# A change to a kernel

A Trainium2 kernel in Tile. Each change is traced through the code before it is run; then its result is given, and at the end why.

## The inputs

From the reference program:

~~~python
D_MODEL = 1024
BATCH = 1
SEQ = 512
DEPTH = 2
DEC_BATCH = 8
DEC_SEQ = 1
PAST_LEN = 2048
PAGE_SIZE = 128
HEAD_DIM = 64
D_MIX = D_MODEL
H_FOX = 6
H_NSA = 6
KV_NSA = 2
G_NSA = H_NSA // KV_NSA
POOL_WINDOWS = (2, 4, 8, 16)
N_POOL_GROUPS = len(POOL_WINDOWS)
C_POOL = D_MIX - (H_FOX + H_NSA) * HEAD_DIM
POOL_GW = C_POOL // N_POOL_GROUPS
POOL_STATE = max(POOL_WINDOWS) - 1
ROT_DIM = HEAD_DIM // 4
ROPE_THETA = 500000.0
Q_BLOCK = 128
CMP_BLOCK = 64
SEL_BLOCK = CMP_BLOCK
TOPK_BLOCKS = 8
WINDOW = 512
D_FF = 4 * D_MODEL
EPS = 1e-6
NEG = -1e30
FORCE = 1e4
SCALE = HEAD_DIM ** -0.5
_IN_SIZES = (H_FOX * HEAD_DIM, H_FOX * HEAD_DIM, H_FOX * HEAD_DIM, H_FOX,
             H_NSA * HEAD_DIM,
             KV_NSA * HEAD_DIM, KV_NSA * HEAD_DIM, KV_NSA * HEAD_DIM,
             KV_NSA * HEAD_DIM, KV_NSA * HEAD_DIM, KV_NSA * HEAD_DIM,
             3 * H_NSA,
             C_POOL)
N_IN = sum(_IN_SIZES)
kernel_name = 'hybrid_fox_nsa_pool_decoder'
~~~

The reference program's inputs, by name, type and shape:

~~~text
x_prompt: float32 [1, 512, 1024]
x_sample: float32 [8, 1, 1024]
cache_fox_kv: float32 [2, 160, 128, 2, 6, 64]
cache_fox_logf: float32 [2, 160, 128, 6]
cache_nsa_kv: float32 [2, 160, 128, 4, 2, 64]
cache_nsa_win: float32 [2, 8, 512, 2, 2, 64]
state_pool: float32 [2, 8, 15, 256]
page_table: int32 [8, 16]
c_prompt: float32 [1, 1024]
c_sample: float32 [8, 1024]
w_ada: float32 [2, 1024, 6144]
b_ada: float32 [2, 6144]
norm_g: float32 [2, 4, 1024]
w_in: float32 [2, 1024, 2584]
b_fox_f: float32 [2, 6]
w_out: float32 [2, 1024, 1024]
w_pool: float32 [2, 4, 64, 64]
pool_scale: float32 [2, 256]
w_ff1: float32 [2, 1024, 4096]
w_ff2: float32 [2, 4096, 1024]
~~~

## The kernel

This version passes the check below. Parts that the changes do not touch are left out, as marked.

~~~python
import math
from contextlib import ExitStack, nullcontext
import numpy as np
import concourse.bass as bass
import concourse.tile as tile
from concourse import mybir
from concourse._compat import with_exitstack
F32 = mybir.dt.float32
F32R = mybir.dt.float32r
BF = mybir.dt.bfloat16
I32 = mybir.dt.int32
AF = mybir.ActivationFunctionType
# ... lines 13 to 18 stand in the diff
W_G, W_F, W_N, W_S = 120, 40, 65, 70
H2 = 260
BIG = 1e30
EPS = 1e-6
WINS = (2, 4, 8, 16)
COL = dict(fq=0, fk=384, fv=768, ff=1152, nq=1158, kc=1542, vc=1670, ks=1798, vs=1926, kw=2054, vw=2182,
           ng=2310, u=2328)
def constants():
    p = np.arange(128)
    c = {}
    c["ident"] = np.eye(128)
    c["tri"] = (p[:, None] <= p[None, :]) * 1.0
    c["stri"] = (p[:, None] > p[None, :]) * 1.0
    c["ones"] = np.ones((128, 128))
    pos = np.concatenate([np.arange(T), np.full(NS, 2048)]).astype(np.float32)
    inv = (np.float32(500000.0) ** (-np.arange(0, 16, 2, dtype=np.float32) / np.float32(16))).astype(np.float32)
    ang = (pos[None, :] * inv[:, None]).astype(np.float32)
    cos, sin = np.cos(ang), np.sin(ang)
    rc, rs = np.ones((128, NT), np.float32), np.zeros((128, NT), np.float32)
    for h in (0, 64):
# ... lines 39 to 80 left out
    off, cols, at = {}, [], 0
    for k, v in c.items():
# ... lines 83 to 89 left out
class Chain:
    def __init__(self, gen, total, ahead=None):
        self.gen, self.total, self.vt, self.done, self.blocked = gen, float(total), 0.0, False, False
        self.ahead = ahead
    def step(self):
# ... lines 95 to 97 left out
        except StopIteration:
            self.done = True
# ... lines 100 to 104 left out
def merge(chains):
    floor = 0.0
    while True:
        live = [c for c in chains if not c.done]
# ... lines 109 to 111 left out
        for c in sorted(live, key=lambda c: c.vt):
            if c.blocked:
                c.vt = max(c.vt, floor)
            if c.step():
                c.blocked = False
                floor = max(floor, min([x.vt for x in live if not x.done and not x.blocked], default=floor))
# ... lines 118 to 122 left out
def trunk(ctx: ExitStack, tc: tile.TileContext, x_prompt, x_sample, cache_fox_kv, cache_fox_logf, cache_nsa_kv,
          cache_nsa_win, state_pool, page_table, c_prompt, c_sample, w_ada, b_ada, norm_g, w_in, b_fox_f, w_out,
# ... lines 125 to 128 left out
    V, S, G, PE = nc.vector, nc.scalar, nc.gpsimd, nc.tensor
    nlayers = L
    def HP():
        return tc.high_priority(offset=AHEAD)
    cp = ctx.enter_context(tc.tile_pool(name="cp", bufs=1))
    big = ctx.enter_context(tc.tile_pool(name="big", bufs=1))
    wk = ctx.enter_context(tc.tile_pool(name="wk", bufs=2))
    pp = ctx.enter_context(tc.tile_pool(name="pp", bufs=1, space=PSUM))
    dr = ctx.enter_context(tc.tile_pool(name="dr", bufs=1, space=bass.MemoryType.DRAM))
    pass
    cst = cp.tile([128, CST.shape[1]], F32, name="cst")
    nc.sync.dma_start(cst, cst_in)
    def C(name, rows=slice(0, 128)):
        a, n = COFF[name]
        return cst[rows, a:a + n]
    ident, ones = C("ident"), C("ones")
    def t520(name):
        return wk.tile([128, NT], F32, name=name, tag="t520", bufs=4)
    banks = dict(g=2, s=2, o=1, v=1, n=1, x=1)
    def ps(name, tag="g"):
        return pp.tile([128, 512], F32, name=name, tag=tag, bufs=banks[tag])
    def acp(out, in_, scale=1.0):
        return S.activation(out, in_, AF.Copy, scale=scale)
    def ring(name, shape=(128, 1536), dt=F32):
        return big.tile(list(shape), dt, name=name, tag="ring", bufs=RING)
    identb = cp.tile([128, 128], BF, name="identb")
    V.tensor_copy(identb, ident)
    cmb = cp.tile([128, 128], BF, name="cmb")
    cm = ring("cm", (128, 128))
    nc.sync.dma_start(cm, cm_in)
    V.tensor_copy(cmb, cm)
    qz = {}
    for e in range(2):
        for i in range(2):
            qz[e, i] = cp.tile([128, 512], F32, name=f"qz{e}{i}")
            G.memset(qz[e, i], 0.0)
    qz_n = [0, 0]
    def next_qz(e):
        qz_n[e] += 1
        return qz[e, qz_n[e] % 2]
    pads = [cp.tile([128, 8, 32], F32, name=f"pads{u}") for u in range(4)]
    for u in range(4):
        V.memset(pads[u], 0.0)
    qc = cp.tile([128, 64], F32, name="qc")
    V.memset(qc, 0.0)
    kb = cp.tile([128, 3, 32], F32, name="kb")
    V.memset(kb, 0.0)
    vx = cp.tile([128, 3, 96], F32, name="vx")
# ... lines 177 to 182 stand in the diff
    V.memset(rows, 0.0)
    nc.sync.dma_start(rows[0:96, 0, :], b_ada.rearrange("l (m c) -> (l m) c", c=128))
    nc.sync.dma_start(rows[0:64, 1, :], norm_g.rearrange("l n (m c) -> (l n m) c", c=128))
    nc.sync.dma_start(rows[64:68, 1, :], pool_scale.rearrange("l (m c) -> (l m) c", c=128))
    p = ps("prow")
    for i in range(2):
        PE.transpose(p[:, i * 128:(i + 1) * 128], rows[:, i, :], ident)
    bT = cp.tile([128, 96], F32, name="bT")
    gT = cp.tile([128, 68], F32, name="gT")
    V.tensor_copy(bT, p[:, 0:96])
    V.tensor_copy(gT, p[:, 128:196])
    bfx = cp.tile([128, 2, 6], F32, name="bfx")
    nc.sync.dma_start(bfx.rearrange("p l h -> p (l h)"), bass.AP(tensor=b_fox_f.tensor, offset=b_fox_f.offset,
                                                               ap=[[0, 128], [1, 12]]))
    pt = page_table
    pgi = ring("pgi", (128, 8, 16), I32)
    nc.sync.dma_start(pgi.rearrange("p b g -> p (b g)"), bass.AP(tensor=pt.tensor, offset=pt.offset,
                                                              ap=[[0, 128], [1, 128]]))
    pgs = cp.tile([128, 8], I32, name="pgs")
    for b in range(8):
        nc.sync.dma_start(pgs[:, b:b + 1], bass.AP(tensor=pt.tensor, offset=pt.offset + 16 * b, ap=[[1, 16], [0, 8], [1, 1]]))
    pg2 = cp.tile([16, 16], I32, name="pg2")
    for k in range(2):
        nc.sync.dma_start(pg2[k * 8:(k + 1) * 8, :], pt)
    pgsf = cp.tile([128, 8], F32, name="pgsf")
    V.tensor_copy(pgsf, pgs)
    idxc = cp.tile([128, 2, 8, 16], I32, name="idxc")
    idxf = cp.tile([128, 2, 8, 8], I32, name="idxf")
    idxl = cp.tile([128, 2, 8], I32, name="idxl")
# ... lines 212 to 223 left out
    base = cp.tile([16, 32], F32, name="base")
    V.tensor_copy(base.rearrange("p (g i) -> p g i", i=2), pg2[:, :, None].to_broadcast([16, 16, 2]))
    V.tensor_scalar(base, base, 256.0, None, op0=OP.mult)
    V.tensor_tensor(base, base, C("jb", slice(0, 16)), op=OP.add)
# ... lines 228 to 230 left out
    def gather(out, view, idx):
        G.indirect_dma_start(out=out, out_offset=None, in_=view,
                             in_offset=bass.IndirectOffsetOnAxis(ap=idx, axis=0))
    items = []
    def win_items(l):
        out = [("win", l, "fg", [(0, COL["ff"], 6), (6, COL["ng"], 18)])]
        order = [("fq", 0), ("fq", 1), ("fq", 2), ("fk", 0), ("fv", 0), ("fk", 1), ("fv", 1), ("fk", 2), ("fv", 2),
                 ("nq", 0), ("nq", 1), ("nq", 2)]
        for n, t in order:
            out.append(("win", l, (n, t), [(0, COL[n] + 128 * t, 128)]))
        for n in ("ks", "vs", "kw", "vw", "kc", "vc"):
            out.append(("win", l, (n, 0), [(0, COL[n], 128)]))
        for t in range(2):
            out.append(("win", l, ("u", t), [(0, COL["u"] + 128 * t, 128)]))
        return out
    def ada_items(l, pn):
        return [("ada", l, pn, k) for k in range(KT)]
    def spread(main, extra):
        out, n = [], len(main)
        for i, m in enumerate(main):
            out.append(m)
            out += extra[len(extra) * i // n:len(extra) * (i + 1) // n]
        return out
    for l in range(nlayers):
        if l == 0:
            items += ada_items(0, 0) + ada_items(0, 1)
# ... lines 257 to 263 stand in the diff
        if l + 1 < nlayers:
            ffs = spread(ffs, sum([ada_items(l + 1, q) for q in range(6)], []))
        items += ffs
    ws = dict(d=0, s=0, raw={}, hi={}, lo={})
    def w_dma(i):
# ... lines 269 to 277 stand in the diff
                src = w_in[l]
                if a == "fg":
                    G.memset(raw[hk], 0.0)
                parts = b
            elif kind == "wout":
                src, parts = w_out[l], [(0, a * 128, 128)]
            elif kind == "ff1":
                src, parts = w_ff1[l], [(0, a[0] * 1024 + a[1] * 128, 128)]
            else:
                src, parts = w_ff2[l, a[0] * 1024:(a[0] + 1) * 1024], [(0, a[1] * 128, 128)]
            src = src.rearrange("(k p) c -> p k c", p=128)
            for dc, sc, n in parts:
# ... lines 290 to 296 stand in the diff
            hi = big.tile([128, 4, 128], F32R, name="wh", tag="wh", bufs=WH)
            lo = big.tile([128, 4, 128], F32R, name="wl", tag="wl", bufs=WH)
            acp(hi, raw)
            V.tensor_tensor(lo, raw, hi.bitcast(F32), op=OP.subtract)
            his.append(hi)
            los.append(lo)
        ws["hi"][i], ws["lo"][i] = his, los
    def w_need(i):
        while ws["s"] <= min(i + 1, len(items) - 1):
            while ws["d"] <= min(ws["s"] + 1, len(items) - 1):
                w_dma(ws["d"])
                ws["d"] += 1
            w_split(ws["s"])
            ws["s"] += 1
# ... lines 311 to 325 stand in the diff
            acp(sb, acc[:, 0:256])
# ... lines 327 to 337 stand in the diff
            cur["i"] += 1
        i = cur["i"]
        cur["i"] += 1
        it = items[i]
# ... lines 342 to 354 stand in the diff
        while cur["i"] < len(items) and items[cur["i"]][0] == "ada":
            do_ada(cur["i"])
            cur["i"] += 1
    def xy(name):
        return big.tile([128, 8, NT], F32, name=name, tag="xy", bufs=2)
    ctok = ring("ctok", (9, 1024))
    nc.sync.dma_start(ctok[0:1, :], c_prompt)
    nc.sync.dma_start(ctok[1:9, :], c_sample)
    V.memset(cT, 0.0)
    p = ps("pc")
    for k in range(8):
        PE.transpose(p[:, k * 16:k * 16 + 9], ctok[:, k * 128:(k + 1) * 128], ident[0:9, 0:9])
    craw = p[:, 0:128].rearrange("p (k t) -> p k t", t=16)[:, :, 0:9]
    ce = wk.tile([128, 8, 9], F32, name="ce", tag="sc", bufs=1)
    S.activation(ce, craw, AF.Exp, scale=-1.0)
    V.tensor_scalar(ce, ce, 1.0, None, op0=OP.add)
    V.reciprocal(ce, ce)
    V.tensor_tensor(cT[:, :, 0:9], ce, craw, op=OP.mult)
    xtok = xy("xtok")
    xt = xtok.rearrange("p k t -> p (k t)")[:, 0:4096].rearrange("p (b d) -> p b d", b=4)
# ... lines 375 to 378 left out
    for k in range(8):
# ... lines 380 to 382 left out
        (acp if k % 2 else V.tensor_copy)(X[:, k, 0:512], p)
# ... lines 384 to 387 left out
    def rstd(ph, ln_next):
        rs = t520("rs")
        for hf in range(2):
            S.activation(rs[:, hf * H2:(hf + 1) * H2], ph[hf][:, 0:H2], AF.Ln, bias=C("eps"), scale=1.0 / D)
        after = S.activation(rs, rs, AF.Exp, scale=-0.5)
# ... lines 393 to 395 left out
    def ln_table(after):
        with tc.issue_after(after.ins):
            S.preload_act_table(AF.Ln)
    def new_act():
        return (big.tile([128, 8, NT], F32R, name="ah", tag="ah", bufs=1),
                big.tile([128, 8, NT], F32R, name="al", tag="al", bufs=1))
    def pre_norm(l, X, gi, sp, bp, fresh=None):
# ... lines 403 to 405 left out
        V.scalar_tensor_tensor(sc, m[:, sp * 8:sp * 8 + 8, :], 1.0, gT[:, go:go + 8, None].to_broadcast([128, 8, 9]),
# ... lines 407 to 409 left out
        for k in range(8):
            if fresh:
                fresh(k)
            sq = t520("sq")
            S.activation(sq, X[:, k, :], AF.Square)
            for hf in range(2):
                PE.matmul(ph[hf][:, 0:H2], ones, sq[:, hf * H2:(hf + 1) * H2], start=k == 0, stop=k == 7)
        rs = rstd(ph, gi == 2)
        hi, lo = new_act()
        for k in range(8):
            t = t520("nt")
            V.tensor_tensor(t[:, 0:512], X[:, k, 0:512], rs[:, 0:512], op=OP.mult)
            S.activation(t[:, 0:512], t[:, 0:512], AF.Identity, bias=sh[:, k, 0:1], scale=sc[:, k, 0:1])
            acp(hi[:, k, 0:512], t[:, 0:512])
            (G if k in (1, 4, 7) else V).tensor_tensor(lo[:, k, 0:512], t[:, 0:512], hi[:, k, 0:512].bitcast(F32), op=OP.subtract)
            if k == 0:
                ts = wk.tile([128, 8, 8], F32, name="ts", bufs=1)
                V.tensor_tensor(ts, X[:, :, 512:520], rs[:, None, 512:520].to_broadcast([128, 8, 8]), op=OP.mult)
                V.tensor_tensor(ts, ts, sc[:, :, 1:9], op=OP.mult)
                V.tensor_tensor(ts, ts, sh[:, :, 1:9], op=OP.add)
                V.tensor_copy(hi[:, :, 512:520], ts)
                V.tensor_tensor(lo[:, :, 512:520], ts, hi[:, :, 512:520].bitcast(F32), op=OP.subtract)
        return hi, lo
    def gates_of(l, gi, gp):
        gg = wk.tile([128, 8, 9], F32, name="gg", bufs=1)
        go = l * 32 + gi * 8
        V.tensor_tensor(gg, mod[l][:, gp * 8:gp * 8 + 8, :], gT[:, go:go + 8, None].to_broadcast([128, 8, 9]), op=OP.mult)
        return gg
    def post_norm(X, O, acc, last=False):
        ph = [ps("pn0"), ps("pn1")]
        for hf in range(2):
            PE.matmul(ph[hf][:, 0:H2], ones, acc[:, hf * H2:(hf + 1) * H2], start=True, stop=True)
        rs = rstd(ph, not last)
        def fresh(k):
            E = G if k in (2, 5) else V
# ... lines 445 to 464 stand in the diff
    def pre_chain(l):
        lf = wk.tile([128, 8, 16, 6], F32, name="lf", tag="prod", bufs=1)
        for b in range(8):
            gather(lf[:, b].rearrange("p r h -> p (r h)"), lfv, idxl[:, l, b:b + 1])
        yield
        bi = wk.tile([128, 8, 16, 6], F32, name="bi", bufs=1)
        V.memset(bi[:, :, 15, :], 0.0)
        for r in range(14, -1, -1):
            V.tensor_tensor(bi[:, :, r, :], bi[:, :, r + 1, :], lf[:, :, r + 1, :], op=OP.add)
        tt = wk.tile([128, 8, 6], F32, name="tt", bufs=1)
        V.tensor_tensor(tt, bi[:, :, 0, :], lf[:, :, 0, :], op=OP.add)
        p = ps("ptt", "v")
        PE.matmul(p[:, 0:48], C("stri"), tt.rearrange("p b h -> p (b h)"), start=True, stop=True)
        V.tensor_tensor(bi, bi, p[:, 0:48].rearrange("p (b h) -> p b h", b=8)[:, :, None, :].to_broadcast([128, 8, 16, 6]),
                        op=OP.add)
        pre[l]["bi"] = bi
        yield
        kvc = []
        for g in range(2):
            acc = ps("pvc", "o")
            for a in range(16):
                for c in range(4):
# ... lines 487 to 490 left out
                    PE.matmul(acc[c * 32:(c + 1) * 32, 0:256], C("avg")[:, 30 - 2 * a:62 - 2 * a], x, start=a == 0, stop=a == 15)
                yield
            x = wk.tile([128, 256], F32, name="kvc", bufs=2)
            acp(x, acc[:, 0:256])
            kvc.append(x)
        p = ps("pkc", "o")
        for g in range(2):
            PE.transpose(p[:, g * 128:(g + 1) * 128], kvc[g][:, 0:128], ident)
        kct = wk.tile([128, 256], F32, name="kct", bufs=1)
        acp(kct, p[:, 0:256])
        pre[l]["kvc"], pre[l]["kct"] = kvc, kct
    ZI = {}
    for t in range(3):
        for j, n in enumerate(("fq", "fk", "fv", "nq")):
            ZI[n, t] = 3 * j + t
    for j, n in enumerate(("kc", "vc", "ks", "vs", "kw", "vw")):
        ZI[n, 0] = 12 + j
    ZI["u", 0], ZI["u", 1] = 18, 19
    ZN = {("nq", 0): 0, ("nq", 1): 1, ("nq", 2): 2, ("ks", 0): 3, ("kw", 0): 4, ("fk", 0): 5, ("fk", 1): 6, ("fk", 2): 7}
    VZ = {("f", 0): 3, ("f", 1): 4, ("f", 2): 5, "ks": 6, "kw": 7}
    shuf = list(range(8, 16)) + list(range(0, 8)) + list(range(16, 32))
    def mixer(l, hi, lo):
        st = {}
        ready = set()
        mhi, mlo = (lambda k: hi[:, k, :]), (lambda k: lo[:, k, :])
# ... lines 516 to 522 stand in the diff
                out = wk.tile([128, 4, 128], F32, name="ktok", tag="ktok", bufs=1)
            else:
                out = wz[:, VZ[key], 0:512].rearrange("p (b c) -> p b c", b=4)
                kvt[key] = out
            p = ps("ptk", "s")
            for b in range(4):
                PE.transpose(p[:, b * 128:(b + 1) * 128], src[:, b * 128:(b + 1) * 128], ident)
            (acp if eng else V.tensor_copy)(out, p.rearrange("p (b c) -> p b c", b=4))
            return out
        def evac(it, hf, acc):
            n = it[2]
            a, b = (0, 260) if hf == 0 else (260, 512)
            w = b - a
            if n == "fg":
                if hf == 0:
                    st["fgT"] = t520("fgT")[0:24, :]
                acp(st["fgT"][:, hf * H2:(hf + 1) * H2], acc[0:24, 0:H2])
                return
            nm, t = n
            z = zs[:, ZI[n], :]
            if nm == "fq":
                if hf == 0:
                    foxT[n] = wz[:, t, :]
                acp(foxT[n][:, a:b], acc[:, 0:w], scale=0.125)
                if hf:
                    V.tensor_scalar(z, acc[:, w:H2], 0.125, None, op0=OP.mult)
            elif nm in ("fk", "fv", "vc", "vs", "vw"):
                if hf == 0:
                    foxT[n] = zn[:, ZN[n], :] if nm == "fk" else t520("zT")
                (acp if nm != "fk" else V.tensor_copy)(foxT[n][:, a:b], acc[:, 0:w])
                if hf:
                    V.tensor_copy(z, acc[:, w:H2])
            elif nm == "u":
                if hf == 0:
                    uT[t] = t520("uT")
                acp(uT[t][:, hf * H2:(hf + 1) * H2], acc[:, 0:H2])
                if hf:
                    V.tensor_copy(z, acc[:, w:H2])
            else:
                if hf == 0:
                    foxT[n] = t520("zr")
                acp(foxT[n][:, hf * H2:(hf + 1) * H2], acc[:, 0:H2], scale=0.125 if nm == "nq" else 1.0)
        def rope(n):
            z = foxT.pop(n)
            o = zn[:, ZN[n], :] if n in ZN else t520("kc")
# ... lines 568 to 573 left out
        def gates():
# ... lines 575 to 584 left out
            V.tensor_tensor(x[:, 0], tg[:, :, 0:6], bfx[:, l, None, :].to_broadcast([128, 5, 6]), op=OP.add)
            V.scalar_tensor_tensor(x[:, 1], x[:, 0], -1.0, x[:, 0], op0=OP.mult, op1=OP.max)
            V.tensor_scalar(x[:, 0], x[:, 0], 0.0, None, op0=OP.min)
            S.activation(x[:, 1], x[:, 1], AF.Exp, scale=-1.0)
            S.activation(tg[:, :, 6:24], tg[:, :, 6:24], AF.Exp, scale=-1.0)
# ... lines 590 to 594 left out
            S.activation(x[:, 2], x[:, 2], AF.Ln)
# ... lines 596 to 617 left out
            V.tensor_tensor(dg, tg[0:8, 4, None, :].to_broadcast([8, 8, 24]),
                            ident[0:8, 0:8, None].to_broadcast([8, 8, 24]), op=OP.mult)
# ... lines 620 to 624 left out
        def gemm_chain():
# ... lines 626 to 630 left out
            for _ in range(21):
                next_gemm("win", mhi, mlo, evac)
                n = items[cur["i"] - 1][2]
# ... lines 634 to 639 left out
                cs = slice(t * 128, t * 128 + 128)
# ... lines 641 to 644 left out
                elif nm in ("kc", "vc", "ks", "vs"):
                    j = ("kc", "vc", "ks", "vs").index(nm)
                    nc.sync.dma_start(nkv[:, :, j, :], tok_major(foxT[n], j % 2, "ks" if nm == "vs" else None))
                    if j < 2:
                        V.tensor_reduce(km[:, j], foxT[n][:, 0:512].rearrange("p (n r) -> p n r", r=64), axis=AX, op=OP.add)
# ... lines 650 to 654 left out
            drain_ada()
            ready.add("g_done")
        def att(i, qzs, kT, nck, vs, gate, ot, first, last):
# ... lines 658 to 660 left out
            for e in range(2):
# ... lines 662 to 664 left out
                P = wk.tile([128, NT], F32, name="P", tag="P", bufs=3)
                if nck is not None:
# ... lines 667 to 669 left out
                    src = P
                else:
                    V.tensor_reduce(st4[:, e, 0:1], sp[:, 0:n], axis=AX, op=OP.max, negate=True)
                    src = sp
                S.activation(P[:, 0:n], src[:, 0:n], AF.Exp, bias=st4[:, e, 0:1], accum_out=st4[:, e, 1:2])
# ... lines 675 to 677 left out
                acp(P[:, 0:n], P[:, 0:n], scale=st4[:, e, 2:3])
# ... lines 679 to 681 left out
            for e in range(2):
# ... lines 683 to 685 left out
                PT = wk.tile([128, NT], F32, name="PT", tag="PT", bufs=2)
                acp(PT[:, 0:n], tp[:, 0:n])
                PTs.append(PT)
            yield 2 * (i + 1) * 0.109
            for j in range(i + 1):
                for e in range(2):
                    PE.matmul(ot[e * 64:(e + 1) * 64, i * 128:(i + 1) * 128], vs[e](j), PTs[e][:, j * 128:(j + 1) * 128],
                              start=first and j == 0, stop=last and j == i, skip_group_check=not first)
            yield (i + 1) * 0.27
        def fox_prompt():
            for t in range(3):
# ... lines 697 to 699 left out
                for e in range(2):
                    p = ps("pnck", "s")
                    for b in range(4):
                        PE.transpose(p[:, b * 128:(b + 1) * 128],
                                     st["nck"][:, b, 2 * t + e:2 * t + e + 1].to_broadcast([128, 128]), ident)
                    x = wk.tile([128, 512], F32, name="nckb", tag="nckb", bufs=2)
                    acp(x, p)
                    nck.append(x)
                qzs = []
                for e in range(2):
                    q, r = next_qz(e), slice(e * 64, e * 64 + 64)
                    (acp if e else V.tensor_copy)(q[r, :], foxT["fq", t][r, 0:512])
# ... lines 712 to 718 left out
                acp(wz[:, t, 0:512], ot)
                ready.add(("cat", t))
        def put(k, src, a, b):
            hi2, lo2 = st["A"]
            acp(hi2[:, k, a:b], src)
            V.tensor_tensor(lo2[:, k, a:b], src, hi2[:, k, a:b].bitcast(F32), op=OP.subtract)
        def nsa_prompt():
# ... lines 726 to 729 left out
            for t in range(3):
                for e in range(2):
                    kv = (2 * t + e) // 3
                    r, s = slice(e * 64, e * 64 + 64), slice(kv * 64, kv * 64 + 64)
# ... lines 734 to 736 left out
            for t in range(3):
                PE.matmul(sc[t * 32:(t + 1) * 32, :], kb[:, t, :], zn[:, t, 0:512], start=True, stop=True)
            scs = wz[0:96, 5, 0:512]
            acp(scs, sc[0:96, :])
# ... lines 741 to 744 left out
            acp(vb, p[0:96, 0:384].rearrange("p (t c) -> p t c", t=3))
# ... lines 746 to 751 left out
            cn = C("cn").rearrange("p (b n) -> p b n", b=4)[:, :, None, :].to_broadcast([128, 4, 6, 8])
            cv = C("cv").rearrange("p (b n) -> p b n", b=4)[:, :, None, :].to_broadcast([128, 4, 6, 8])
            V.tensor_tensor(pc, sv, cn, op=OP.add)
            cs = wk.tile([128, 2, 4, 6], F32, name="cs", bufs=1)
            V.tensor_reduce(cs[:, 0], pc, axis=AX, op=OP.max)
            V.tensor_tensor(pc, pc, cs[:, 0, :, :, None].to_broadcast([128, 4, 6, 8]), op=OP.subtract)
            S.activation(pc, pc, AF.Exp)
            V.tensor_reduce(cs[:, 1], pc, axis=AX, op=OP.add)
# ... lines 760 to 763 left out
            V.tensor_tensor(pc, pc, cs[:, 1, :, :, None].to_broadcast([128, 4, 6, 8]), op=OP.mult)
# ... lines 765 to 768 left out
            acp(pct, p[0:96, :])
            yield 0.5
            for t in range(3):
                qzs, vss, vws = [], [], []
                for e in range(2):
                    kv = (2 * t + e) // 3
                    q = next_qz(kv)
                    (acp if e else V.tensor_copy)(q[kv * 64:kv * 64 + 64, :], zn[e * 64:e * 64 + 64, t, 0:512])
# ... lines 777 to 782 left out
                for i in range(4):
                    gs = [tg[:, i, 6 + (2 * t + e) * 3 + 1:6 + (2 * t + e) * 3 + 2] for e in range(2)]
                    gw = [tg[:, i, 6 + (2 * t + e) * 3 + 2:6 + (2 * t + e) * 3 + 3] for e in range(2)]
                    yield from att(i, qzs, zn[:, ZN["ks", 0], :], None, vss, gs, ot, False, False)
                    yield from att(i, qzs, zn[:, ZN["kw", 0], :], None, vws, gw, ot, False, True)
                acp(zn[:, t, 0:512], ot)
                ready.add(("cat", 3 + t))
        def pool_chain():
# ... lines 791 to 794 left out
            for g in range(4):
                r = slice((g % 2) * 64, (g % 2) * 64 + 64)
# ... lines 797 to 799 left out
            for t in range(2):
                PE.matmul(pst[:, t * 16:(t + 1) * 16], stt[:, t * 128:(t + 1) * 128],
                          C("psel", slice(0, 120))[:, t * 16:(t + 1) * 16], start=True, stop=True)
# ... lines 803 to 808 left out
            acp(pls, ptl[:, 0:256])
            nc.sync.dma_start(pool_p[l, 0], pls[113:128, :])
            yield 0.9
            hi64 = slice(64, 128)
            for t in range(2):
# ... lines 814 to 816 left out
                d = t520("pd")
                for s in range(nst + 1):
                    w = 1 << s
                    last = s == nst
                    r = hi64 if last else slice(0, 128)
                    o = zn[:, 5 + s % 2, 0:512]
                    V.tensor_copy(o[r, 0:w], cur_t[r, 0:w])
                    V.tensor_tensor(o[r, w:512], cur_t[r, w:512], cur_t[r, 0:512 - w], op=OP.add)
                    for rr, want in ((slice(0, 64), nst - 1), (hi64, nst)):
                        if s == want:
                            V.tensor_scalar(d[rr, 0:512], o[rr, :], C("pw")[rr, t:t + 1], None, op0=OP.mult)
                            V.tensor_tensor(d[rr, 0:16], o[rr, 0:16], C("pc")[rr, t * 16:(t + 1) * 16], op=OP.mult)
                    cur_t = o
                for e in range(2):
                    r = slice(e * 64, e * 64 + 64)
                    V.tensor_tensor(d[r, 512:520], ss[r, t, e], u[r, 512:520], op=OP.add)
                V.tensor_scalar(d[:, 512:520], d[:, 512:520], C("pw")[:, t:t + 1], None, op0=OP.mult)
                V.tensor_tensor(d, d, u, op=OP.subtract)
                for hf in range(2):
                    p = ps("ppo")
# ... lines 837 to 842 stand in the diff
            while "fox_s" not in ready:
                yield None
            st["A"] = new_act()
            for k in (0, 1, 2, 6, 7, 3, 4, 5):
# ... lines 847 to 853 stand in the diff
        def to_tok(names, dst, tag):
            for a in range(0, len(names), 4):
                part = names[a:a + 4]
                p = ps("ptt", tag)
                for j, n in enumerate(part):
                    PE.transpose(p[0:8, j * 128:(j + 1) * 128], zs[:, ZI[n], :], ident)
                acp(dst[:, a * 128:(a + len(part)) * 128], p[0:8, 0:len(part) * 128])
        ztok = wk.tile([128, 1152], F32, name="ztok", bufs=1)
        def weigh(S4, P, nh, nm, lsum):
            k = S4.shape[1]
            mx = wk.tile([128, 6], F32, name="mx", bufs=4)
            V.tensor_reduce(mx[:, 0:nh], S4.rearrange("p k x -> p x k"), axis=AX, op=OP.max)
            p = ps("pmx", "x")
            PE.transpose(p[0:nh, 0:128], mx[:, 0:nh], ident)
            V.tensor_reduce(nm, p[0:nh, 0:128], axis=AX, op=OP.max, negate=True)
            PE.matmul(p[:, 128:128 + nh], nm.to_broadcast([nh, 128]), ident[0:nh, 0:nh], start=True, stop=True)
            V.tensor_tensor(S4, S4, p[:, None, 128:128 + nh].to_broadcast([128, k, nh]), op=OP.add)
            S.activation(P, S4.rearrange("p k (f h) -> p (k f) h", h=3), AF.Exp)
            V.tensor_reduce(lsum.rearrange("p (f h) -> p f h", h=3), P.rearrange("p (k f) h -> p f h k", k=k),
                            axis=AX, op=OP.add)
# ... lines 874 to 877 left out
        def load_win(b):
            w = ring("wt")[:, 0:1024]
            src = cache_nsa_win[l, b].rearrange("r s k d -> r (s k d)")
            for p0, np_, ln in ((0, 112, 1024), (112, 15, 1024), (127, 1, 768)):
                nc.sync.dma_start(w[p0:p0 + np_, 0:ln], bass.AP(tensor=src.tensor, offset=src.offset + (4 * p0 + 1) * 256,
# ... lines 883 to 908 left out
        def load_q(i):
            if i < 16:
                qb[i] = wk.tile([128, 384], F32, name="qb", bufs=2)
                src = qscr[l][i % 8:i % 8 + 1, i // 8 * 384:i // 8 * 384 + 384]
                nc.sync.dma_start(qb[i], src.to_broadcast([128, 384]))
        def fox_sample():
# ... lines 915 to 921 left out
            for n in range(32):
                b, j = divmod(n, 4)
                if j == 0:
                    load_q(b + 1)
                    acc = ps("pvf", "v")
# ... lines 927 to 931 left out
                for i, x in enumerate(xs):
                    kk = x[:, :, 0:384]
                    (G if i == 0 else V).tensor_tensor(kk, kk, qb[b][:, None, :].to_broadcast([128, 2, 384]), op=OP.mult)
                    V.tensor_reduce(S4[:, 2 * i:2 * i + 2], kk.rearrange("p r (h d) -> p r h d", d=64), axis=AX, op=OP.add)
# ... lines 936 to 938 left out
                for r in range(4):
                    for f in range(2):
                        c = (r % 2) * 2 + f
                        PE.matmul(acc[c * 32:(c + 1) * 32, 0:192], pads[j][:, 2 * r + f, :],
# ... lines 943 to 945 left out
                if j == 3:
                    accm[b] = wk.tile([128, 192], F32, name="accm", bufs=3)
                    acp(accm[b], acc[:, 0:192])
# ... lines 949 to 954 left out
        def fox_tok():
# ... lines 956 to 961 left out
            for e in range(2):
                r = slice(e * 64, e * 64 + 64)
# ... lines 964 to 972 left out
        def fox_final(g, nmS, lS, accm):
            bs = slice(2 * g, 2 * g + 2)
# ... lines 975 to 977 left out
            V.tensor_tensor(nd, nmS.rearrange("h b j -> h (b j)")[:, :, None].to_broadcast([6, 8, 6]),
                            ident[0:6, None, 0:6].to_broadcast([6, 8, 6]), op=OP.mult)
# ... lines 980 to 984 left out
            V.tensor_reduce(M[:, 0], mS.rearrange("p b j h -> p b h j"), axis=AX, op=OP.max)
            V.tensor_tensor(M[:, 0], M[:, 0], sn[:, bs], op=OP.max)
            w = wk.tile([128, 2, 4, 6], F32, name="fw", bufs=1)
            V.tensor_tensor(w, mS, M[:, 0, :, None, :].to_broadcast([128, 2, 4, 6]), op=OP.subtract)
            V.tensor_tensor(M[:, 1], sn[:, bs], M[:, 0], op=OP.subtract)
            S.activation(w, w, AF.Exp)
            S.activation(M[:, 1], M[:, 1], AF.Exp)
            wl = wk.tile([128, 2, 4, 6], F32, name="fwl", bufs=1)
            V.tensor_tensor(wl, w, p[:, 0:48].rearrange("p (b j h) -> p b j h", b=2, j=4), op=OP.mult)
            V.tensor_reduce(M[:, 2], wl.rearrange("p b j h -> p b h j"), axis=AX, op=OP.add)
# ... lines 995 to 997 left out
            V.tensor_tensor(w, w, M[:, 2, :, None, :].to_broadcast([128, 2, 4, 6]), op=OP.mult)
            wv = w.rearrange("p b j h -> p b (j h)")
            V.tensor_tensor(wv, wv, C("rsel")[:, None, :].to_broadcast([128, 2, 24]), op=OP.mult)
            wh = wk.tile([128, 2, 6], F32, name="wh6", bufs=1)
            V.tensor_reduce(wh, w.rearrange("p b j h -> p b h j"), axis=AX, op=OP.add)
# ... lines 1003 to 1008 left out
            for e in range(2):
                r = slice(e * 64, e * 64 + 64)
                V.tensor_tensor(vn[r], zs[r, 6:9, bs], M[r, 1].rearrange("p b (t e) -> p e t b", e=2)[:, e], op=OP.mult)
            V.tensor_tensor(cats[:, 0:3, bs], vn, p[:, 0:6].rearrange("p (t c) -> p t c", t=3), op=OP.add)
        def nsa_sample():
# ... lines 1014 to 1026 left out
            V.tensor_tensor(sc, p[0:64, 0:256], C("cd", slice(0, 64)), op=OP.add)
            V.tensor_reduce(sm[:, 0:1], sc, axis=AX, op=OP.max, negate=True)
            S.activation(sc, sc, AF.Exp, bias=sm[:, 0:1], accum_out=sm[:, 1:2])
# ... lines 1030 to 1033 left out
            PE.matmul(p[0:16, 0:256], C("g16", slice(0, 64)), sc, start=True, stop=True)
            imp = wk.tile([16, 32], F32, name="imp", bufs=1)
            V.tensor_reduce(imp, p[0:16, 0:256].rearrange("p (b n) -> p n b", b=8), axis=AX, op=OP.add)
# ... lines 1037 to 1040 left out
            acp(pt_, p[:, 0:128].rearrange("p (g c) -> p g c", g=2))
# ... lines 1042 to 1049 left out
            on = wk.tile([128, 2, 8, 3], F32, name="on", bufs=1)
# ... lines 1051 to 1054 left out
            jj = C("jj", slice(0, 16))
            rr = wk.tile([16, 2, 30, 30], BF, name="rr", tag="prod", bufs=1)
            r1, r2 = rr[:, 0], rr[:, 1]
            si, sj = s[:, None, :].to_broadcast([16, 30, 30]), s[:, :, None].to_broadcast([16, 30, 30])
            V.tensor_tensor(r1, jj[:, None, :].to_broadcast([16, 30, 30]), jj[:, :, None].to_broadcast([16, 30, 30]), op=OP.is_lt)
# ... lines 1060 to 1064 left out
            V.tensor_reduce(rk, r1, axis=AX, op=OP.add)
            oh = wk.tile([16, 5, 30], F32, name="oh", tag="dgx", bufs=1)
            V.tensor_tensor(oh, rk[:, None, :].to_broadcast([16, 5, 30]), jj[:, 0:5, None].to_broadcast([16, 5, 30]), op=OP.is_equal)
            V.tensor_tensor(oh, oh, base[:, None, 1:31].to_broadcast([16, 5, 30]), op=OP.mult)
            sb = wk.tile([16, 8], F32, name="sb", bufs=1)
            V.tensor_reduce(sb[:, 1:6], oh, axis=AX, op=OP.add)
            V.tensor_copy(sb[:, 0:1], base[:, 0:1])
            V.tensor_copy(sb[:, 6:8], base[:, 31:32].to_broadcast([16, 2]))
            V.tensor_scalar(sb, sb, float(l * NPOOL * 256), None, op0=OP.add)
            dg = wk.tile([16, 16, 8], F32, name="dgs", tag="dgx", bufs=1)
            V.tensor_tensor(dg, sb[:, None, :].to_broadcast([16, 16, 8]), ident[0:16, 0:16, None].to_broadcast([16, 16, 8]), op=OP.mult)
            dv = dg.rearrange("p c (t e) -> p e (c t)", e=2)
            p = ps("pix", "n")
            for e in range(2):
                PE.matmul(p[:, 0:64], C("e01", slice(0, 16))[:, e * 128:(e + 1) * 128], dv[:, e], start=e == 0, stop=e == 1)
# ... lines 1080 to 1090 left out
        def key_sample():
# ... lines 1092 to 1096 left out
            acc = {}
            for b in range(8):
                v = b % 4
                load_q(9 + b)
                for c, nm in ((0, "w"), (1, "s")):
                    if v == 0:
                        acc[c] = ps("pv" + nm, "vn"[c])
                    xs = take() * 2 if c == 0 else take(2)
                    for kv in range(2):
# ... lines 1106 to 1110 left out
                        (G if kv == 0 and c == 0 else V).tensor_tensor(
                            pr, K[:, :, None, :].to_broadcast([128, 4, 3, 64]),
                            q[:, None, :, :].to_broadcast([128, 4, 3, 64]), op=OP.mult)
                        V.tensor_reduce(S4, pr, axis=AX, op=OP.add)
                        if c == 1:
                            V.tensor_tensor(S4, S4, C("smask")[:, :, None].to_broadcast([128, 4, 3]), op=OP.add)
                        hs = slice(kv * 3, kv * 3 + 3)
# ... lines 1118 to 1120 left out
                        for j in range(4):
                            PE.matmul(acc[c][j * 32:(j + 1) * 32, kv * 64:kv * 64 + 64], pads[v][:, 4 * kv + j, :],
# ... lines 1123 to 1125 left out
                    if v == 3:
                        aw = wk.tile([128, 128], F32, name="aw", bufs=4)
                        acp(aw, acc[c][:, 0:128])
# ... lines 1129 to 1142 left out
                tm = wk.tile([128, 2, 8, 3], F32, name="tm", bufs=2)
                V.tensor_tensor(tm, po[:, 0:64].rearrange("p (k x) -> p k x", k=2)[:, :, 0:24].rearrange("p k (b g) -> p k b g", g=3),
                                cf[:, c].rearrange("p b (k g) -> p k b g", k=2), op=OP.mult)
                V.tensor_tensor(on, on, tm, op=OP.add)
            for h in range(6):
                kv, g = divmod(h, 3)
                r = slice((h % 2) * 64, (h % 2) * 64 + 64)
                V.tensor_copy(cats[r, 3 + h // 2, :], on[r, kv, :, g])
            yield 2.0
            ready.add("nsa_s")
        def stream():
            yield from fox_sample()
            yield from key_sample()
        def u_sample():
            while ("u", 1) not in ready:
                yield None
            ztu = ztok[64:72, 0:256]
            to_tok([("u", 0), ("u", 1)], ztu, "n")
            nc.sync.dma_start(pool_s[l][:, 14, :], ztu)
            yield 0.3
# ... lines 1163 to 1169 stand in the diff
        if l == 0:
            w_need(0)
            drain_ada()
            for _ in pre_chain(0):
                pass
            hl = pre_norm(l, X, 0, 1, 0)
        nc.sync.dma_start(xscr[l], X.rearrange("p k t -> p (k t)"))
        hi, lo = mixer(l, *hl)
        O = xy("O")
        X = xy("X")
        nc.sync.dma_start(X.rearrange("p k t -> p (k t)"), xscr[l])
# ... lines 1181 to 1189 stand in the diff
        for q in range(4):
            A = []
            for j in range(4):
                x = ring("a2", (128, 3, NT), F32R)
                A += [x[:, i, :] for i in range(3)]
            A += [wk.tile([128, NT], F32R, name="a2p", tag="P", bufs=3) for j in range(3)]
            A += [wk.tile([128, NT], F32R, name="a2q", tag="PT", bufs=2)]
            if q == 3:
                acc = t520("sqa")
                gg = gates_of(l, 3, 5)
            def ev1(it, hf, ps_):
                m = it[2][1]
                if hf == 0:
                    st1[m] = t520("rl")
                r = st1[m]
                S.activation(r[:, hf * H2:(hf + 1) * H2], ps_[:, 0:H2], AF.Relu)
                if hf:
                    S.activation(r, r, AF.Square)
                    V.tensor_copy(A[2 * m], r)
                    V.tensor_tensor(A[2 * m + 1], r, A[2 * m].bitcast(F32), op=OP.subtract)
            st1 = {}
            for m in range(8):
                next_gemm("ff1", lambda k: hi[:, k, :], lambda k: lo[:, k, :], ev1)
                next(fill, None)
            def ev2(it, hf, ps_):
                m = it[2][1]
                s = slice(hf * H2, (hf + 1) * H2)
                if q == 0:
                    acp(F[:, m, s], ps_[:, 0:H2])
# ... lines 1219 to 1225 stand in the diff
        for _ in fill:
            pass
        drain_ada()
        fresh = post_norm(X, F, acc, l + 1 == nlayers)
        if l + 1 < nlayers:
            hl = pre_norm(l + 1, X, 0, 1, 0, fresh)
        else:
            for k in range(8):
                fresh(k)
    Y = xy("Y")
    yt = Y.rearrange("p k t -> p (k t)")[:, 0:4096].rearrange("p (b d) -> p b d", b=4)
    for b in range(4):
        for hk in range(2):
            p = ps("py")
            for k in range(4):
                PE.transpose(p[:, k * 128:(k + 1) * 128], X[:, hk * 4 + k, b * 128:(b + 1) * 128], ident)
            (acp if hk else V.tensor_copy)(yt[:, b, hk * 512:(hk + 1) * 512], p)
        nc.sync.dma_start(y_p[0].rearrange("(b p) d -> p b d", p=128)[:, b, :], yt[:, b, :])
    ys = ring("ys", (8, 1024))
    for hk in range(2):
        p = ps("py")
        for k in range(4):
            PE.transpose(p[0:8, k * 128:(k + 1) * 128], X[:, hk * 4 + k, 512:520], ident)
        acp(ys[:, hk * 512:(hk + 1) * 512], p[0:8, :])
    nc.sync.dma_start(y_s.rearrange("b o d -> (b o) d"), ys)
_INS = ['x_prompt', 'x_sample', 'cache_fox_kv', 'cache_fox_logf', 'cache_nsa_kv', 'cache_nsa_win', 'state_pool',
        'page_table', 'c_prompt', 'c_sample', 'w_ada', 'b_ada', 'norm_g', 'w_in', 'b_fox_f', 'w_out', 'w_pool',
# ... lines 1253 to 1257 left out
def kernel(**inputs):
# ... lines 1259 to 1264 left out
    for name in _INS:
        a = np.ascontiguousarray(inputs[name])
        arrays[f"in_{name}_dram"] = a
        args.append(nc.dram_tensor(f"in_{name}_dram", a.shape, _mybir.dt.from_np(a.dtype), kind="ExternalInput").ap())
    arrays["in_cst_dram"] = CST
    args.append(nc.dram_tensor("in_cst_dram", CST.shape, F32, kind="ExternalInput").ap())
    arrays["in_cm_dram"] = CM
    args.append(nc.dram_tensor("in_cm_dram", CM.shape, F32, kind="ExternalInput").ap())
    for i, (shape, dtype) in enumerate(_OUTS):
        dt = _mybir.dt.from_np(np.dtype(dtype))
        args.append(nc.dram_tensor(f"out_{i}_dram", shape, dt, kind="ExternalOutput").ap())
# ... lines 1276 to 1279 left out
~~~

## The check

Each version is built for the chip and then run in the instruction-level simulator with its race detector on. The run must end, and the outputs must be finite and agree with the reference within bounds. A version can fail by a data race, a semaphore race, a deadlock, NaN or inf, wrong values, a read of memory that it has not written, or a refusal by the build. The simulator fills memory that was never written with NaN and refuses most reads of bytes that still belong to an earlier tile. Tile gives a tile its slot at its first write; tiles of one tag take their slots in the order in which the code first writes them, while other ready work may be reordered; a deadlock over slots is found when the kernel is built.

## Change 1, to the kernel above

~~~diff
--- before.py
+++ after.py
@@ -13,6 +13,7 @@
 OP = mybir.AluOpType
 AX = mybir.AxisListType.X
 PSUM = bass.MemoryType.PSUM
+ROWS = ("ada", "row")
 L, D, T, NS, NT, DFF, NPG, NPOOL = 2, 1024, 512, 8, 520, 4096, 16, 160
 KT = D // 128
 AHEAD, RING, WR, WH = 300, 5, 4, 3
@@ -177,6 +178,8 @@
     V.memset(vx, 0.0)
     pcp = cp.tile([128, 4, 6, 16], F32, name="pcp")
     V.memset(pcp, 0.0)
+    catp = cp.tile([128, 8, 32], F32, name="catp")
+    V.memset(catp, 0.0)
     wpb = cp.tile([128, 2, 128], F32, name="wpb")
     V.memset(wpb, 0.0)
     rows = ring("rows", (128, 2, 128))
@@ -257,7 +260,8 @@
             items += spread(win_items(0), sum([ada_items(0, q) for q in range(2, 6)], []))
         else:
             items += win_items(l)
-        ffs = [("wout", l, m, None) for m in range(8)]
+        items += [("wout", l, m, None) for m in range(8)] + [("row", l, 0, k) for k in range(KT)]
+        ffs = []
         for q in range(4):
             ffs += [("ff1", l, (q, m), None) for m in range(8)]
             ffs += [("ff2", l, (q, m), None) for m in range(8)]
@@ -269,9 +273,10 @@
         kind, l, a, b = items[i]
         raw = [big.tile([128, 4, 128], F32, name="wr", tag="wr", bufs=WR) for _ in range(2)]
         for hk in range(2):
-            if kind == "ada":
+            if kind in ROWS:
                 nc.sync.dma_start(raw[hk].rearrange("p k c -> p (k c)"),
-                                  w_ada[l, b * 128:(b + 1) * 128, a * 1024 + hk * 512:a * 1024 + hk * 512 + 512])
+                                  (w_ada if kind == "ada" else w_out)[l, b * 128:(b + 1) * 128,
+                                                                      a * 1024 + hk * 512:a * 1024 + hk * 512 + 512])
                 continue
             ks = slice(hk * 4, hk * 4 + 4)
             if kind == "win":
@@ -290,7 +295,7 @@
                 nc.sync.dma_start(raw[hk][:, :, dc:dc + n], src[:, ks, sc:sc + n])
         ws["raw"][i] = raw
     def w_split(i):
-        if items[i][0] == "ada":
+        if items[i][0] in ROWS:
             return
         his, los = [], []
         for raw in ws["raw"].pop(i):
@@ -311,15 +316,15 @@
     mod = [cp.tile([128, 48, 9], F32, name=f"mod{l}") for l in range(L)]
     cT = cp.tile([128, 8, 32], F32, name="cT")
     cur = dict(i=0, ada=None)
-    def do_ada(i):
-        _, l, pn, k = items[i]
+    def do_row(i, rows, done):
+        k = items[i][3]
         w_need(i)
         raw = [r.rearrange("p k c -> p (k c)") for r in ws["raw"].pop(i)]
         if k == 0:
             cur["ada"] = ps("pada", "n")
         acc = cur["ada"]
         for c in range(4):
-            PE.matmul(acc[c * 32:(c + 1) * 32, 0:256], cT[:, k, :], raw[c // 2][:, (c % 2) * 256:(c % 2 + 1) * 256],
+            PE.matmul(acc[c * 32:(c + 1) * 32, 0:256], rows[:, k, :], raw[c // 2][:, (c % 2) * 256:(c % 2 + 1) * 256],
                       start=k == 0, stop=k == KT - 1)
         if k == KT - 1:
             sb = wk.tile([128, 256], F32, name="adasb", bufs=1)
@@ -327,11 +332,15 @@
             p = ps("pmod", "n")
             for hf in range(2):
                 PE.transpose(p[:, hf * 128:(hf + 1) * 128], sb[:, hf * 128:(hf + 1) * 128], ident)
+            done(p[:, 0:256].rearrange("p (f c t) -> p f c t", f=2, c=4))
+    def do_ada(i):
+        _, l, pn, k = items[i]
+        def done(q):
             mv = mod[l][:, pn * 8:(pn + 1) * 8, :].rearrange("p (c f) t -> p f c t", f=2)
             bv = bT[:, l * 48 + pn * 8:l * 48 + pn * 8 + 8].rearrange("p (c f) -> p f c", f=2)
             for hf in range(2):
-                V.tensor_tensor(mv[:, hf], p[:, hf * 128:(hf + 1) * 128].rearrange("p (c t) -> p c t", t=32)[:, :, 0:9],
-                                bv[:, hf, :, None].to_broadcast([128, 4, 9]), op=OP.add)
+                V.tensor_tensor(mv[:, hf], q[:, hf, :, 0:9], bv[:, hf, :, None].to_broadcast([128, 4, 9]), op=OP.add)
+        do_row(i, cT, done)
     def next_gemm(kind, mhi, mlo, evac):
         while items[cur["i"]][0] == "ada":
             do_ada(cur["i"])
@@ -342,13 +351,12 @@
         assert it[0] == kind, (it, kind)
         w_need(i)
         hi, lo = ws["hi"].pop(i), ws["lo"].pop(i)
-        for hf in range(2):
-            c0 = hf * H2
+        for hf, (c0, c1) in enumerate(((0, T),) if kind == "wout" else ((0, H2), (H2, NT))):
             acc = ps("pg")
             n = 0
             for k in range(8):
                 for w, a in ((hi, mhi), (lo, mhi), (hi, mlo)):
-                    PE.matmul(acc[:, 0:H2], w[k // 4][:, k % 4, :], a(k)[:, c0:c0 + H2], start=n == 0, stop=n == 23)
+                    PE.matmul(acc[:, 0:c1 - c0], w[k // 4][:, k % 4, :], a(k)[:, c0:c1], start=n == 0, stop=n == 23)
                     n += 1
             evac(it, hf, acc)
     def drain_ada():
@@ -445,20 +453,19 @@
             E.tensor_tensor(O[:, k, :], O[:, k, :], rs, op=OP.mult)
             E.tensor_tensor(X[:, k, :], X[:, k, :], O[:, k, :], op=OP.add)
         return fresh
-    def gated(O, gg, acc, m, hf, src, first=False):
-        a, b = (0, 260) if hf == 0 else (260, 512)
-        s = slice(hf * H2, (hf + 1) * H2)
+    def gated(O, gg, acc, m, src, a, b, first=False):
         if m == 0:
-            S.activation(acc[:, s], src, AF.Square)
+            S.activation(acc[:, a:b], src, AF.Square)
         else:
             sq = t520("sq")
-            S.activation(sq[:, 0:H2], src, AF.Square)
-            V.tensor_tensor(acc[:, s], acc[:, s], sq[:, 0:H2], op=OP.add)
-        i = acp(O[:, m, a:b], src[:, 0:b - a], scale=gg[:, m, 0:1])
+            S.activation(sq[:, 0:b - a], src, AF.Square)
+            V.tensor_tensor(acc[:, a:b], acc[:, a:b], sq[:, 0:b - a], op=OP.add)
+        e = min(b, 512)
+        i = acp(O[:, m, a:e], src[:, 0:e - a], scale=gg[:, m, 0:1])
         if first:
             ln_table(i)
-        if hf:
-            V.tensor_tensor(O[:, m, 512:520], src[:, b - a:H2], gg[:, m, 1:9], op=OP.mult)
+        if b > 512:
+            V.tensor_tensor(O[:, m, 512:b], src[:, e - a:b - a], gg[:, m, 1:9], op=OP.mult)
     xscr = [dr.tile([128, 8 * NT], F32, name=f"xscr{l}") for l in range(L)]
     qscr = [dr.tile([8, 768], F32, name=f"qscr{l}") for l in range(L)]
     pre = [{} for _ in range(L)]
@@ -516,7 +523,7 @@
         zs = wk.tile([128, 20, 8], F32, name="zs", bufs=1)
         zn = xy("zn")
         wz = xy("wz")
-        cats = wk.tile([128, 8, 8], F32, name="cats", bufs=1)
+        cats = catp[:, :, 0:8]
         foxT, kvt, uT = {}, {}, {}
         def tok_major(src, eng, key=None):
             if key is None:
@@ -837,6 +844,7 @@
                     PE.matmul(p[:, 0:H2], wpb[:, t, :], d[:, hf * H2:(hf + 1) * H2], start=True, stop=True)
                     S.activation(zn[:, 7 - 2 * t, hf * H2:(hf + 1) * H2], p[:, 0:H2], AF.Copy,
                                  scale=gT[:, 64 + l * 2 + t:65 + l * 2 + t])
+                V.tensor_copy(cats[:, 6 + t, :], zn[:, 7 - 2 * t, 512:520])
                 ready.add(("cat", 6 + t))
                 yield 0.9
         def put_chain():
@@ -847,7 +855,7 @@
                 while ("cat", k) not in ready:
                     yield None
                 if k >= 6:
-                    put(k, zn[:, 19 - 2 * k, :], 0, 520)
+                    put(k, zn[:, 19 - 2 * k, 0:512], 0, 512)
                 else:
                     put(k, (wz if k < 3 else zn)[:, k % 3, 0:512], 0, 512)
                 yield 0.02
@@ -1163,7 +1171,6 @@
         merge([Chain(gemm_chain(), W_G), Chain(fox_prompt(), W_F), Chain(nsa_prompt(), W_N), Chain(pool_chain(), 3),
                Chain(stream(), W_S, HP), Chain(fox_tok(), 2),
                Chain(nsa_sample(), 8, HP), Chain(u_sample(), 1), Chain(put_chain(), 1)])
-        put(slice(0, 6), cats[:, 0:6, :], 512, 520)
         return st["A"]
     hl = None
     for l in range(nlayers):
@@ -1181,9 +1188,20 @@
         acc = t520("sqa")
         gg = gates_of(l, 1, 2)
         def ev_out(it, hf, ps_):
-            gated(O, gg, acc, it[2], hf, ps_[:, 0:H2], it[2] + hf == 0)
+            gated(O, gg, acc, it[2], ps_[:, 0:T], 0, T, it[2] == 0)
         for m in range(8):
             next_gemm("wout", lambda k: hi[:, k, :], lambda k: lo[:, k, :], ev_out)
+        def done(q):
+            os = wk.tile([128, 2, 8, 8], F32, name="os", bufs=1)
+            for f in range(2):
+                V.tensor_copy(os[:, 0].rearrange("p (c f) t -> p f c t", f=2)[:, f], q[:, f, :, 0:8])
+            V.tensor_tensor(O[:, :, 512:520], os[:, 0], gg[:, :, 1:9], op=OP.mult)
+            V.tensor_tensor(os[:, 1], os[:, 0], os[:, 0], op=OP.mult)
+            V.tensor_reduce(acc[:, 512:520], os[:, 1].rearrange("p m t -> p t m"), axis=AX, op=OP.add)
+        for _ in range(KT):
+            drain_ada()
+            do_row(cur["i"], catp, done)
+            cur["i"] += 1
         hi, lo = pre_norm(l, X, 2, 4, 3, post_norm(X, O, acc))
         F = xy("F")
         fill = pre_chain(l + 1) if l + 1 < nlayers else iter(())
@@ -1219,7 +1237,7 @@
                 else:
                     V.tensor_tensor(F[:, m, s], F[:, m, s], ps_[:, 0:H2], op=OP.add)
                 if q == 3:
-                    gated(F, gg, acc, m, hf, F[:, m, s])
+                    gated(F, gg, acc, m, F[:, m, s], hf * H2, (hf + 1) * H2)
             for m in range(8):
                 next_gemm("ff2", lambda k: A[2 * k], lambda k: A[2 * k + 1], ev2)
                 next(fill, None)
~~~

### Trace

1. The diff in order.
- `ROWS = ("ada", "row")`: a module constant for two item kinds.
- `catp`: [128, 8, 32] F32 in `cp`, 1024 B per partition, memset to zero.
- Items: eight `wout`, then eight `("row", l, 0, k)`, with `ffs` now holding only ff1/ff2.
- `w_dma`, `w_split`: row items load contiguous rows of `w_out` into `wr` and are not split.
- `do_ada` becomes `do_row(i, rows, done)` plus a `done` callback; PSUM tag `n`, tile `adasb`.
- `next_gemm`: `wout` takes one pass of columns 0:512; other kinds take 0:260 and 260:520.
- `gated`: takes explicit `a, b`.
- Mixer: `cats` is a view of `catp`; pool samples are copied to `cats[:, 6 + t, :]`; `put` for k>=6 covers 512 columns; the final `put` of columns 512:520 goes.
- `ev_out`, a new `done` with tile `os` (512 B), a row loop, and a new `gated` call for `F`.

2. Item order. For l=0 the list is 16 ada items, 20 or so win items with ada q=2..5 between them, wout 0..7, row 0..7, then ffs with the ada items of layer 1 spread in. `spread` appends the main item first, so the item after row 7 is ff1 (0,0). Can an ada group be half done when the rows start, so that `cur["ada"]` is overwritten? The `drain_ada()` ending `gemm_chain` consumes the trailing ada of layer 0, and the ada of layer 1 come only after the first ff1. `assert it[0] == kind` holds for the first wout and for the first ff1 after `cur["i"] += 1` eight times. Closed.

3. Weight loads. For row k, `kind, l, a, b = items[i]` gives a=0, b=k, so the source is `w_out[l, k*128:(k+1)*128, hk*512:hk*512+512]`, a [128, 512] block matching `raw[hk]` flattened. Both halves of the 1024 output columns are covered.

4. Could the `wr` slots deadlock? WR=4 and each item takes two. `w_need(wout7)` leaves s past row0 and d past row1; wout7's raws were consumed by its split. `w_need(row0)` then issues the load of row2, which needs row0's two slots, freed by row0's matmuls written later on PE. Those matmuls need only row0's loads, `catp` and the `n` bank; none depends on row2's load, so there is no cycle. At row7, `w_split(ff1_0)` needs two `wh` and two `wl` of three each, and no row holds any; the load of ff1_1 needs row7's slots, freed by row7's matmuls, again independent. Closed.

5. Row matmul. `PE.matmul(acc[c * 32:(c + 1) * 32, 0:256], rows[:, k, :], raw[c // 2][...])`: K=128, M=32, N=256, both operands F32 in SBUF. Output channels c*256..c*256+255 for token t land on partition c*32+t. The four c start at partitions 0, 32, 64, 96, one quadrant each. `start=k == 0` clears `has_written` over the bank times the quadrants written only, as the Trainium skill's PSUM page states, so the four open groups do not clear each other. All 32 rows of each quadrant are written because `catp` has 32 columns. `sb` is therefore fully written before the transposes.

6. Who writes `catp` before row 0? Columns 8:32 come from `V.memset(catp, 0.0)`. Blocks 0:3 come from `cats[:, 0:3, bs]`, two samples per group g. Blocks 3..5 come from `cats[r, 3 + h // 2, :]` for h=0..5, with r covering both halves. Blocks 6 and 7 come from the new `V.tensor_copy(cats[:, 6 + t, :], zn[:, 7 - 2 * t, 512:520])`. Its source was written by the hf=1 activation over 260:520. For t=0 that is zn[:,7], for t=1 zn[:,5], matching `19 - 2 * k` at k=6 and 7. The calls that reach `fox_final` are left out; the old final `put` read the same six blocks over all eight samples. `merge` ends before rows are written, so Tile sees each write before the read. In layer 1 the writes follow layer 0's reads on the same tile, a tracked WAR. Closed.

7. Is the now unwritten 512:520 of `st["A"]` read? Outside `put`, the only reader of the mixer's `hi, lo` is the `wout` call, with `a(k)[:, 0:512]`. `pre_norm` then makes new tiles and writes all their columns. No stale read. The output `acc[:, 0:512]` is 2048 B, exactly one bank, and N=512 is the moving limit in the TensorE page of the Trainium skill.

8. Callback layout. Transpose hf puts channel hf*128+partition of each c group at column c*32+t, so `"p (f c t) -> p f c t"` with f=2, c=4 leaves t=32. The channel block is m = 2c+f. `os[:, 0].rearrange("p (c f) t -> p f c t", f=2)[:, f]` is [128, 4, 8] at m = 2c+f, matching `q[:, f, :, 0:8]`. The ada callback uses the same order with 0:9. Each V instruction has at most one PSUM input. Then `O[:, :, 512:520]` gets os times `gg[:, :, 1:9]`, and `catp` column t is sample t, whose gate is t+1. Correct.

9. Norm sums. `ev_out` at m=0 writes acc[:, 0:512]; m=1..7 add `sq[:, 0:512]`. The callback reduces the ungated squares over m into acc[:, 512:520], where the view "p t m" gives [128, 8]. `post_norm` reads acc 0:260 and 260:520, all written; its `fresh` reads O over 520, also written. For m=0, e=512 and `b > 512` is false, so no PSUM column beyond the bank is touched.

10. The F path. hf=0: a=0, b=260, e=260. hf=1: a=260, b=520, e=512, the copy reads src[:, 0:252] and the V line reads src[:, 252:260] into F[:, m, 512:520]. Squares are taken before the in-place scaling. Same arithmetic as the old code.

11. PSUM tag `n`, one slot. `pada` is released after `acp(sb, acc[:, 0:256])`, then `pmod` is written. Its last reads are the two copies in `done`. Mixer users of `n` are written earlier and complete without the rows. `t520` has four slots: acc stays live while one `sq` per m rotates, fewer than before. `xy` still sees X reloaded and O written once zn and wz are released; the added read of zn is inside the mixer.

12. Precision and table. The sample rows use a plain fp32 product in place of the hi/lo split, which should not lose accuracy. `ln_table` fires once at m=0; after it only Square and Copy run before Ln, which the ScalarE page of the Trainium skill puts among the fillers present in every set (copy by name).

13. Space. Added: 1024 B for `catp` and 512 B for `os`; removed: 256 B for `cats`. Net 1280 B. The full total cannot be formed because many tiles are left out.

14. Weighing. No fault came out of the steps. The riskiest new access is the row matmul's read of all 32 columns and 8 blocks of `catp`; it closes on `V.memset(catp, 0.0)` and the new copy into `cats[:, 6 + t, :]`. The remaining doubt is SBUF space, with 1280 B of growth. The forecast is a pass.

Verdict before the run: it passes the check (chance of passing: 85 in 100).

### Result

The version passed the check.

## Why change 1 passed

A near version deadlocked:

~~~text
DeadlockException: Deadlock detected!
Tile gg_11331 (needed by I-11332, InstTensorTensor from kernel.py::443) is waiting for a slot of tag 'gg' (without tag= or offset=, a tile's tag is its name) of pool 'wk' (bufs=1); all of that tag's slots are held by gg_6655.
Tile pmod_7132 (needed by I-7133, InstMatmult from kernel.py::333) is waiting for a slot of tag 'n' of pool 'pp' (bufs=1); all of that tag's slots are held by pada_7109.
Tile wh_7357 (needed by I-7359, InstActivation from kernel.py::152) is waiting for a slot of tag 'wh' (without tag= or offset=, a tile's tag is its name) of pool 'big' (bufs=3); all of that tag's slots are held by wh_7118, wh_7122, wh_7353.
[cut]
~~~

From that version to this one:

~~~diff
--- before.py
+++ after.py
@@ -261,5 +261,6 @@
         else:
             items += win_items(l)
-        ffs = [("wout", l, m, None) for m in range(8)] + [("row", l, 0, k) for k in range(KT)]
+        items += [("wout", l, m, None) for m in range(8)] + [("row", l, 0, k) for k in range(KT)]
+        ffs = []
         for q in range(4):
             ffs += [("ff1", l, (q, m), None) for m in range(8)]
~~~

The riskiest place is the order of `items`. `do_row` keeps its partial sums in one tile, `cur["ada"] = ps("pada", "n")`, and tag `n` has one slot (`n=1` in `banks`). An ada group and a row group therefore must not be open together. The passing version appends the `wout` and `row` items straight to `items` and sets `ffs = []`. Then `spread(ffs, ...)` puts the next layer's ada items only among ff1 and ff2, after the last row.

In the near version the rows stood in `ffs`, so `spread` also placed ada items among the `wout` and `row` items. `for _ in range(KT): drain_ada()` then ran ada steps between row steps. A new group at `k == 0` replaced `cur["ada"]`, and the later steps of the other group went to the wrong tile.

The message fits: `pmod_7132` waits for tag `n`, held by `pada_7109`. By the order that `spread` gives, the last row step evacuated the newer tile, which an ada group had opened, while that same tile still had later ada steps to take, so its slot could not be freed before `pmod`. The wait for `wh` is likely part of the loop: those later ada steps stand behind ff1 splits, and the `wh` slots are held by ff1 weights whose matmuls need the norm that follows the rows. The wait for `gg` is likely knock-on. The deciding rule comes from the code and the message: one slot, and one `cur["ada"]` shared by two kinds of group.

On a chip. No chip run of this version is shown, and a pass in the simulator leaves that open.

The trace in hindsight. The forecast was right. Step 2 decided it: it asked whether `cur["ada"]` could be overwritten by a half-done group, and closed it with "the ada of layer 1 come only after the first ff1". That is the property the near version lacked. Step 11 covers the single slot of tag `n`, but leans on step 2 for the order. Steps 6 and 13 rested partly on left-out lines; the pass settles both, the writes of `catp` and the space, for the simulator's build. Recounted: 16 ada items at the head of layer 0, 21 win items ("20 or so" in step 2), 1024 + 512 - 256 = 1280 B in step 13. Step 12 claims too much for Square: the ScalarE page names relu, copy, identity and abs as the fillers in every set, not Square.

To carry over. When a second kind of work item shares one accumulator variable and a one-slot PSUM tag with an existing kind, check in the built item list, after any interleaving such as `spread`, that no group of one kind opens while a group of the other is unfinished.
